# A change to a kernel

A Trainium2 kernel in Tile. Each change is traced through the code before it is run; then its result is given, and at the end why.

## The inputs

From the reference program:

~~~python
D_MODEL = 2048
BATCH = 1
SEQ = 256
DEPTH = 2
N_A_LAYERS = DEPTH // 2
N_B_LAYERS = DEPTH - N_A_LAYERS
EPS = 1e-6
SSM_EXPAND = 2
D_INNER = SSM_EXPAND * D_MODEL
SSM_HEAD_DIM = 64
SSM_HEADS = D_INNER // SSM_HEAD_DIM
SSM_GROUPS = 8
SSM_HEADS_PER_GROUP = SSM_HEADS // SSM_GROUPS
D_STATE = 128
CONV_WIDTH = 4
SSD_CHUNK = 128
D_BC = SSM_GROUPS * D_STATE
D_XBC = D_INNER + 2 * D_BC
D_IN_PROJ = D_INNER + D_XBC + SSM_HEADS
ATT_HEAD_DIM = 128
ATT_HEADS = D_MODEL // ATT_HEAD_DIM
D_ATT = ATT_HEADS * ATT_HEAD_DIM
Q_BLOCK = 128
FFN_MULT_OF = 256
D_FF = -(-8 * D_MODEL // (3 * FFN_MULT_OF)) * FFN_MULT_OF
kernel_name = 'yoco_mamba2_fox_hybrid'
_drawn_inputs = setup_inputs
def setup_inputs(seed: int = 0) -> dict:
    key = jax.random.key(seed)
    ks = jax.random.split(key, 24)
    f32 = jnp.float32
    def nrm(k, shape, scale):
        return jax.random.normal(k, shape, f32) * scale
    def gain(k, shape):
        return 1.0 + 0.02 * jax.random.normal(k, shape, f32)
    x = nrm(ks[0], (BATCH, SEQ, D_MODEL), 1.0)
    a_norm_w = gain(ks[1], (N_A_LAYERS, D_MODEL))
    a_in_proj = nrm(ks[2], (N_A_LAYERS, D_MODEL, D_IN_PROJ), D_MODEL ** -0.5)
    a_conv_w = nrm(ks[3], (N_A_LAYERS, CONV_WIDTH, D_XBC), CONV_WIDTH ** -0.5)
    a_conv_b = nrm(ks[4], (N_A_LAYERS, D_XBC), 0.02)
    dt0 = jnp.exp(jax.random.uniform(ks[5], (N_A_LAYERS, SSM_HEADS), f32, math.log(1e-3), math.log(1e-1)))
    a_dt_bias = dt0 + jnp.log(-jnp.expm1(-dt0))
    a_A_log = jnp.log(jax.random.uniform(ks[6], (N_A_LAYERS, SSM_HEADS), f32, 1.0, 16.0))
    a_D = 1.0 + 0.1 * jax.random.normal(ks[7], (N_A_LAYERS, SSM_HEADS), f32)
    a_gnorm_w = gain(ks[8], (N_A_LAYERS, D_INNER))
    a_out_proj = nrm(ks[9], (N_A_LAYERS, D_INNER, D_MODEL), D_INNER ** -0.5)
    kv_norm_w = gain(ks[10], (D_MODEL,))
    w_kvf = nrm(ks[11], (D_MODEL, 2 * D_ATT + ATT_HEADS), D_MODEL ** -0.5)
    b_f = jax.random.uniform(ks[12], (ATT_HEADS,), f32, 1.0, 4.0)
    k_norm_w = gain(ks[13], (ATT_HEAD_DIM,))
    b_norm_w = gain(ks[14], (N_B_LAYERS, D_MODEL))
    w_q = nrm(ks[15], (N_B_LAYERS, D_MODEL, D_ATT), D_MODEL ** -0.5)
    q_norm_w = gain(ks[16], (N_B_LAYERS, ATT_HEAD_DIM))
    w_o = nrm(ks[17], (N_B_LAYERS, D_ATT, D_MODEL), D_ATT ** -0.5)
    ffn_norm_w = gain(ks[18], (DEPTH, D_MODEL))
    w_gate_up = nrm(ks[19], (DEPTH, D_MODEL, 2 * D_FF), D_MODEL ** -0.5)
    w_down = nrm(ks[20], (DEPTH, D_FF, D_MODEL), D_FF ** -0.5)
    return {'x': x, 'a_norm_w': a_norm_w, 'a_in_proj': a_in_proj, 'a_conv_w': a_conv_w,
            'a_conv_b': a_conv_b, 'a_dt_bias': a_dt_bias, 'a_A_log': a_A_log, 'a_D': a_D,
            'a_gnorm_w': a_gnorm_w, 'a_out_proj': a_out_proj, 'kv_norm_w': kv_norm_w,
            'w_kvf': w_kvf, 'b_f': b_f, 'k_norm_w': k_norm_w, 'b_norm_w': b_norm_w,
            'w_q': w_q, 'q_norm_w': q_norm_w, 'w_o': w_o, 'ffn_norm_w': ffn_norm_w,
            'w_gate_up': w_gate_up, 'w_down': w_down}
def setup_inputs(seed=0):
    import zlib
    import numpy as np
    out = dict(_drawn_inputs(seed))
    spreads = {}
    factors = {'a_gnorm_w': 3.396,
     'kv_norm_w': 8.0,
     'k_norm_w': 8.0,
     'b_norm_w': 8.0,
     'q_norm_w': 8.0,
     'ffn_norm_w': 3.52}
    for name, (base, spread) in spreads.items():
        noise = np.random.default_rng([zlib.crc32(name.encode()), seed]).standard_normal(out[name].shape)
        drawn = base * np.exp(spread * noise) if base else spread * noise
        out[name] = jnp.asarray(drawn.astype(out[name].dtype))
    for name, factor in factors.items():
        out[name] = (out[name] * factor).astype(out[name].dtype)
    return out
~~~

## The kernel

This version passes the check below. Parts that the changes do not touch are left out, as marked.

~~~python
from collections import deque
from contextlib import ExitStack
import concourse.bass as bass
import concourse.tile as tile
from concourse import mybir
from concourse.masks import make_identity, make_upper_triangular
from concourse._compat import with_exitstack
F32 = mybir.dt.float32
F32R = mybir.dt.float32r
AF = mybir.ActivationFunctionType
ALU = mybir.AluOpType
AX = mybir.AxisListType
PSUM = bass.MemoryType.PSUM
DRAM = bass.MemoryType.DRAM
P = 128
T = 256
NT = T // P
DM = 2048
KD = DM // P
NB = 512
DI = 4096
G = 8
NH = 64
HPG = NH // G
HD = 64
DFF = 5632
NFB = DFF // NB
AH = 16
EPS = 1e-6
SCALE = 128.0 ** -0.5
BIG = 1e30
KT = 4
WOUT, DN0, DN1 = (4, 6), (3, 7), (3, 6, 9)
WARM = 9
RAW = 6
SPL = 4
PACE = (224, 6, 12)
LAT = 0.4
STEP = 1.3
AHEAD = (4.0, 4.0, 4.0)
C_AN, C_F0, C_KV, C_BN, C_F1 = 0, 16, 32, 48, 64
C_GN = 80
C_QW, C_KW = 112, 113
C_CW = 114
NCOLS = C_CW + 48 * 5
R_DTB, R_AL, R_D, R_BF = 0, 64, 128, 192
NROWS = 208
class Do(tuple):
    def __add__(self, other):
        return Do(tuple(self) + tuple(other))
def E(us):
    return Do((("E", us, None),))
def V(us):
    return Do((("V", us, None),))
def A(us, table=None):
    return Do((("A", us, table),))
def Q(us):
    return Do((("Q", us, None),))
EXP, SILU = "exp", "silu"
SYNC = object()
EVAC = object()
class Task:
    def __init__(self, gen, queue, ready=0.0):
        self.gen, self.queue, self.ready = gen, queue, ready
        self.done, self.evac, self.sync, self.on, self.last = False, False, False, None, "E"
class Flow:
    def __init__(self):
        self.urgent, self.mid, self.lazy = deque(), deque(), deque()
        self.at = {"E": 0.0, "A": 0.0, "V": 0.0, "Q": 0.0}
        self.table, self.current = None, None
    def spawn(self, gen, queue=None):
        q = self.urgent if queue is None else queue
        t = Task(gen, q, max(self.at["E"], self.current.ready if self.current else 0.0))
        q.append(t)
        return t
    def work(self, eng, us, ready=0.0, table=None):
        if table is not None and table != self.table:
            self.table = table
            us += 1.3
        self.at[eng] = max(self.at[eng], ready) + us
        return self.at[eng]
# ... lines 82 to 99 left out
    def waits(self, t):
        if t.on is not None and t.on.done:
            t.ready = max(t.ready, t.on.ready)
            t.on = None
        return t.on is not None
    def pump(self):
        for q, ahead in ((self.urgent, AHEAD[0]), (self.mid, AHEAD[1]), (self.lazy, AHEAD[2])):
            while q:
                t = q[0]
                now = self.at["E"]
                if t.done:
                    q.popleft()
                elif self.waits(t) or t.ready > now + (-LAT if t.sync else ahead):
                    break
                elif max(self.at["A"], self.at["V"]) > now + ahead:
                    return
                else:
                    self.advance(t)
    def finish_all(self, lazy=True):
        for q in (self.urgent, self.mid, self.lazy) if lazy else (self.urgent, self.mid):
            while q:
                self.finish(q[-1])
                q.popleft()
    def finish(self, t, evac=False):
        while not (t.evac if evac else t.done):
            first = t.queue[0]
            if first.done:
                t.queue.popleft()
            elif self.waits(first):
                self.finish(first.on)
            else:
                self.advance(first)
class Slot:
    def __init__(self, summed=False):
        self.tile, self.task, self.summed, self.sums, self.adder = None, None, summed, None, None
class Unit:
    def __init__(self, blk, kg, src, width, ks, step=2):
        self.blk, self.kg, self.src, self.width, self.ks = blk, kg, src, width, ks
        self.pieces = [list(range(a, min(a + step, len(ks)))) for a in range(0, len(ks), step)]
        self.raw, self.dead = None, False
class Sum:
    def __init__(self, one, other):
        self.one, self.other, self.tile, self.made = one, other, None, False
class Block:
    def __init__(self, xs, done, fills=None, wcol=None):
        self.xs, self.done, self.fills, self.wcol = xs, done, fills, wcol
        self.units, self.ps, self.task, self.after = [], None, None, None
class Cross:
    def __init__(self, left, right, parts, made):
        self.left, self.right, self.parts, self.made, self.ps = left, right, parts, made, {}
        self.order = "fdcaegb" if made else "dgacebf"
class Group:
    def __init__(self, cross, units, x, first, last):
        self.cross, self.units, self.x, self.first, self.last = cross, units, x, first, last
@with_exitstack
def kernel_body(ctx: ExitStack, tc: tile.TileContext, xT_d, x_d, cols_d, rows_d, wdt_d, win_d,
                     wout_d, gu0_d, dn0_d, wq_d, wk_d, wf_d, wv_d, wo_d, gu1_d, dn1_d, out_d):
    nc = tc.nc
    ctx.enter_context(tc.manual_schedule())
    const = ctx.enter_context(tc.tile_pool(name="const", bufs=1))
    slots = ctx.enter_context(tc.tile_pool(name="slots", bufs=15))
    wraw = ctx.enter_context(tc.tile_pool(name="wraw", bufs=RAW))
    wspl = ctx.enter_context(tc.tile_pool(name="wspl", bufs=SPL))
    work = ctx.enter_context(tc.tile_pool(name="work", bufs=4))
    phase = ctx.enter_context(tc.tile_pool(name="phase", bufs=1))
    small = ctx.enter_context(tc.tile_pool(name="small", bufs=4))
    acc = ctx.enter_context(tc.tile_pool(name="acc", bufs=4, space=PSUM))
    mis = ctx.enter_context(tc.tile_pool(name="mis", bufs=4, space=PSUM))
    dram = ctx.enter_context(tc.tile_pool(name="dram", bufs=1, space=DRAM))
    uid = [0]
    def nm(s):
        uid[0] += 1
        return f"{s}_{uid[0]}"
    def slot(shape, dtype=F32, name="sl"):
        return slots.tile(shape, dtype, tag="slot", name=nm(name))
    def bank(shape):
        return mis.tile(shape, F32, tag="mis", name=nm("mis"))
    def tok(name):
        return work.tile([P, NB], F32, tag="tok", name=nm(name))
    def tiny(width, name):
        return small.tile([P, width], F32, tag=f"{name}{width}", name=nm(name))
    flow = Flow()
    spawn = flow.spawn
    def split_hi(hi, src, scal=None):
        if scal is None:
            nc.scalar.copy(out=hi, in_=src)
        else:
            nc.scalar.activation(hi, src, AF.Copy, scale=scal)
    def split_lo(hi, lo, src, scal=None):
        if scal is None:
            nc.vector.tensor_tensor(out=lo, in0=src, in1=hi.bitcast(F32), op=ALU.subtract)
        else:
            nc.vector.scalar_tensor_tensor(out=lo, in0=src, scalar=scal, in1=hi.bitcast(F32),
                                           op0=ALU.mult, op1=ALU.subtract)
    def split(hi, lo, src, scal=None):
        split_hi(hi, src, scal)
        split_lo(hi, lo, src, scal)
    cols = const.tile([P, NCOLS], F32, name="cols")
    rows = const.tile([P, NROWS], F32, name="rows")
    nc.sync.dma_start(out=cols, in_=cols_d)
    table = const.tile([P, 8], F32, name="table")
    nc.vector.memset(table, 0.0)
    nc.scalar.copy(out=table, in_=table)
    ident = const.tile([P, P], F32, name="ident")
    make_identity(nc, ident)
    triu = const.tile([P, P], F32, name="triu")
    make_upper_triangular(nc, triu)
    ones = const.tile([P, P], F32, name="ones")
    nc.gpsimd.memset(ones, 1.0)
    mhalf = const.tile([P, 4], F32, name="mhalf")
    nc.gpsimd.memset(mhalf, -0.5)
    amask = const.tile([P, 2, P], F32, name="amask")
# ... lines 212 to 214 left out
    h = const.tile([P, NT, DM], F32, name="h")
    def col(i):
        return cols[:, i:i + 1]
    blocks = []
    sums = []
    def halves(b, kg, src, ks):
        w = src.rearrange("p (k n) -> p k n", n=NB)
        return [Unit(b, kg, w[:, 2 * i:2 * i + 2], NB, ks[i]) for i in range(2)]
    def wide(xs, src, done, fills=None, wcol=None):
        b = Block(xs, done, fills, wcol)
        for kg in range(len(xs)):
            b.units += halves(b, kg, src[kg], ([0, 1], [2, 3]))
        blocks.append(b)
    def narrow(xs, src, width, done, wcol=None):
        b = Block(xs, done, None, wcol)
        b.units.append(Unit(b, 0, src, width, list(range(KT * len(xs))), NB // width))
        blocks.append(b)
    def pair(xs, sources, done, fills, crossed, parts, made=False):
        both = [Block(xs, d, f) for d, f in zip(done, fills)]
        x = Cross(*both, parts, made)
        order, rights = [], []
        for kg in range(len(xs)):
            us = [halves(b, kg, src[kg], ([0, 2], [1, 3])) for b, src in zip(both, sources)]
            if kg in crossed:
                if not (made and kg > crossed[0]):
                    order += rights
                    rights = []
                (b11, b21), (b12, b22) = us
                if made:
                    c, a = Sum(b22.src, b12.src), Sum(b22.src, b21.src)
                    sums.extend((c, a))
                    first = {"f": b12, "d": b21, "c": Unit(None, kg, c, NB, [1, 3]),
                             "a": Unit(None, kg, a, NB, [1, 3]), "g": b11}
                else:
                    first = {"d": b21, "g": b11, "+": b22, "f": b12}
                order.append(Group(x, first, xs[kg], kg == crossed[0], kg == crossed[-1]))
            else:
                for b, u in zip(both, us):
                    b.units += u
                order += us[0]
                rights += us[1]
        if made and len(crossed) > 1:
            n = next(i for i in range(len(order) - 1, 0, -1) if isinstance(order[i], Group))
            both[0].after = order.pop(n)
            order.append(both[0].after)
        blocks.append(order + rights)
    def next_sum():
        new = next((v for v in sums if v.tile is None), None)
        old = next((v for v in sums if v.tile is not None and not v.made), None)
        if new is not None:
            new.tile = dram.tile([P, 2, NB], F32, name=nm("wsum"))
            nc.sync.dma_start(out=new.tile, in_=new.one)
        if old is not None:
            nc.gpsimd.dma_start(out=old.tile, in_=old.other, accum_op=ALU.add)
            old.made = True
    def slot_of(s):
        t = None
        while t is not s.task:
            t = s.task
            flow.finish(t)
        return s.tile
    def load(u, apart=False, before=None):
        u.raw = wraw.tile([P, len(u.ks), u.width], F32, tag="wraw", name=nm("wraw"))
        src = u.src
        if isinstance(src, Sum):
            while not src.made:
                next_sum()
            src = src.tile
        for js in u.pieces if apart else [range(len(u.ks))]:
            if before is not None:
                before([u.ks[j] for j in js])
            nc.sync.dma_start(out=u.raw[:, js[0]:js[-1] + 1, :], in_=src[:, js[0]:js[-1] + 1, :])
    def split_piece(u, js):
# ... lines 288 to 291 left out
        wcol = u.blk.wcol
        u.dead = js is u.pieces[-1]
        if u.width < NB:
            both = wspl.tile([P, n, 2, u.width], F32R, tag="whi", name=nm("whi"))
# ... lines 296 to 300 left out
        hi = wspl.tile([P, n, u.width], F32R, tag="whi", name=nm("whi"))
        lo = wspl.tile([P, n, u.width], F32R, tag="wlo", name=nm("wlo"))
        if wcol is None:
            split(hi, lo, raw)
        else:
            for i, j in enumerate(js):
                split(hi[:, i, :], lo[:, i, :], raw[:, i, :], col(wcol + u.kg * KT + u.ks[j]))
        return hi, lo, ready
    def split_cross(group, name):
        us = group.units
        def add(out, in0, in1):
            flow.work("V", 1.22, flow.at["E"])
            nc.vector.tensor_tensor(out=us[out].raw, in0=us[in0].raw, in1=us[in1].raw, op=ALU.add)
        if group.cross.made:
            place, dead = {"e": "c", "b": "c"}, {"f": "f", "c": "d", "a": "a", "g": "g", "b": "c"}
            early, late = {}, {"c": ("c", "c", "d"), "e": ("c", "c", "g")}
        else:
            place, dead = {"a": "d", "c": "+", "e": "d", "b": "+"}, {"c": "g", "e": "d", "b": "+", "f": "f"}
            early = {"g": ("+", "f", "+"), "c": ("d", "f", "d")}
            late = {"d": ("d", "d", "+"), "c": ("+", "g", "d")}
        src = us[place.get(name, name)].raw
        hi = wspl.tile([P, 2, NB], F32R, tag="whi", name=nm("whi"))
        lo = wspl.tile([P, 2, NB], F32R, tag="wlo", name=nm("wlo"))
        split_hi(hi, src)
        if name in early:
            add(*early[name])
        split_lo(hi, lo, src)
        ready = flow.work("V", 1.22, flow.work("A", 1.05, flow.at["E"]) + LAT)
        if name in late:
            add(*late[name])
        if name in dead:
            us[dead[name]].dead = True
        return hi, lo, ready
    def cross_step(group, name, parts):
        hi, lo, ready = parts
        flow.work("E", 0.0, ready)
        x, act = group.cross, group.x
        s = slot_of(act)
        if act.adder is not None:
# ... lines 340 to 345 left out
        ps = x.ps[name]
        def a_of(part, p):
            if name in "dgb":
                k, t = {"d": (1, 0), "g": (0, 0), "b": (0, 1)}[name]
                return s[:, part, 2 * p + k, t * P:(t + 1) * P]
            return act.sums[:, "acef".index(name), part, p, :]
# ... lines 352 to 363 left out
    def finish_block(b):
        b.task = spawn(b.done(b.ps))
        if b.fills is not None:
            b.fills.task = b.task
    def stream(pre_load, pre_split):
        pieces, units = [], []
        for b in blocks:
            for u in b.units if isinstance(b, Block) else b:
                if isinstance(u, Group):
                    pieces += [(u, n) for n in u.cross.order]
                    units += u.units.values()
                else:
                    pieces += [(u, ks) for ks in u.pieces]
                    units.append(u)
        parts = {}
        loaded, dead = [0], [0]
        def load_on():
            while dead[0] < len(units) and units[dead[0]].dead:
                dead[0] += 1
            while loaded[0] < min(dead[0] + RAW, len(units)):
                i = loaded[0]
                if i in pre_load:
                    pre_load[i]()
                pace = PACE[1] if i < PACE[0] else PACE[2]
                if i % pace == pace - 1:
                    next_sum()
                load(units[i], i == 0, load_x0 if i < 2 else None)
                loaded[0] += 1
        def split_to(n):
            for i in range(len(parts), min(n, len(pieces))):
                u, js = pieces[i]
                if i in pre_split:
                    pre_split[i]()
                parts[i] = split_cross(u, js) if isinstance(u, Group) else split_piece(u, js)
                load_on()
        load_on()
        split_to(SPL - 1)
        held = deque()
        for i, (u, ks) in enumerate(pieces):
# ... lines 403 to 422 left out
            if b.ps is None:
# ... lines 424 to 426 left out
                b.ps = [acc.tile([P, u.width], F32, tag="acc", name=nm("acc")) for _ in range(NT)]
# ... lines 428 to 446 left out
    def rsqrt_of(ss, n, width):
        ms = tiny(width, "ms")
        nc.vector.tensor_scalar(out=ms, in0=ss, scalar1=1.0 / n, scalar2=EPS, op0=ALU.mult, op1=ALU.add)
        r = tiny(width, "rs")
        nc.gpsimd.tensor_tensor(out=r, in0=ms, in1=mhalf[:, :width], op=ALU.pow)
        return r
    def sumsq(src, out1):
        nc.scalar.activation(tok("junk"), src, AF.Square, accum_out=out1)
    def to_slot(dst, src, wcol):
        s = dst.tile = slot([P, 2, KT, T], F32R, "xT")
        for half in range(2):
            ps = bank([P, 2, T])
            for f in range(2):
                for t in range(NT):
                    nc.tensor.transpose(ps[:, f, t * P:(t + 1) * P], src(t, 2 * half + f), ident)
            yield E(0.43)
            if wcol is None:
                split(s[:, 0, 2 * half:2 * half + 2, :], s[:, 1, 2 * half:2 * half + 2, :], ps)
                yield A(0.48) + V(0.6)
            else:
                for f in range(2):
                    k = 2 * half + f
                    split_hi(s[:, 0, k, :], ps[:, f, :], col(wcol + k))
                for f in range(2):
                    k = 2 * half + f
                    split_lo(s[:, 0, k, :], s[:, 1, k, :], ps[:, f, :], col(wcol + k))
                yield A(0.72) + V(0.8)
            if dst.summed:
                yield from sums_of(dst, half, ps, wcol)
    def sums_of(dst, half, ps, wcol):
        y = tok("y").rearrange("p (f t) -> p f t", t=T)
        for f in range(2):
            nc.scalar.activation(y[:, f], ps[:, f, :], AF.Copy, scale=col(wcol + 2 * half + f))
        yield A(0.9)
        yield from sums_from(dst, half, y)
    def sums_from(dst, half, y):
        if half == 0:
            dst.sums = slot([P, 4, 2, 2, P], F32R, "xS")
        s = tok("xsum").rearrange("p (n t) -> p n t", t=P)
        sub = ALU.subtract
        nc.vector.tensor_tensor(out=s[:, 0], in0=y[:, 1, P:], in1=y[:, 0, P:], op=sub)
        nc.vector.tensor_tensor(out=s[:, 1], in0=y[:, 1, :P], in1=y[:, 1, P:], op=sub)
        nc.vector.tensor_tensor(out=s[:, 2], in0=y[:, 1, :P], in1=s[:, 0], op=sub)
        nc.vector.tensor_tensor(out=s[:, 3], in0=y[:, 0, :P], in1=s[:, 2], op=sub)
        yield V(0.9)
        split(dst.sums[:, :, 0, half, :], dst.sums[:, :, 1, half, :], s)
        yield A(0.6) + V(0.6)
    def add_sums(dst):
        def run():
            if not dst.task.done:
                yield dst.task
            s = dst.tile
            for half in range(2):
                y = tok("y").rearrange("p (f t) -> p f t", t=T)
                part = [s[:, i, 2 * half:2 * half + 2, :].bitcast(F32) for i in range(2)]
                nc.vector.tensor_tensor(out=y, in0=part[0], in1=part[1], op=ALU.add)
                yield V(0.66)
                yield from sums_from(dst, half, y)
        dst.adder = spawn(run(), flow.lazy)
    def h_slot(dst, j, wcol):
        yield from to_slot(dst, lambda t, f: h[:, t, (4 * j + f) * P:(4 * j + f + 1) * P],
                           None if wcol is None else wcol + 4 * j)
    def softplus(v, n):
        tmp = tok("sp")
        av, u, z, z2 = (tmp[:, i * P:i * P + n] for i in range(4))
        nc.vector.scalar_tensor_tensor(out=av, in0=v, scalar=-1.0, in1=v, op0=ALU.mult, op1=ALU.max)
        nc.scalar.activation(u, av, AF.Exp, scale=-1.0)
        yield V(0.15) + A(0.15, EXP)
        nc.vector.tensor_scalar(out=av, in0=u, scalar1=2.0, scalar2=None, op0=ALU.add)
        nc.vector.reciprocal(out=av, in_=av)
        nc.vector.tensor_tensor(out=z, in0=u, in1=av, op=ALU.mult)
# ... lines 518 to 530 left out
    def of_h(j):
        return [[h[:, t, i * NB:(i + 1) * NB] for t in range(NT)] for i in (j, j + 1)]
    def tt(out, in0, in1, op=ALU.add):
        nc.vector.tensor_tensor(out=out, in0=in0, in1=in1, op=op)
        return V(0.66)
    def parts_to_h(j):
        def run(x):
            m, ((l0, l1), (r0, r1)), sub = x.ps, of_h(j), ALU.subtract
            v, w = tok("d"), tok("w")
            nc.scalar.copy(out=v, in_=m["d"])
            yield A(0.48)
            yield tt(l0, l0, v)
            yield tt(v, m["e"], v, sub)
            yield tt(w, m["a"], v)
            yield tt(v, m["c"], v, sub)
            yield tt(r0, r0, w)
            yield tt(w, w, m["c"], sub)
            yield tt(l1, l1, v)
            yield tt(r1, r1, w)
        return run
    def out_stage(xs, w_d, wcol, crossed, summed=(), later=()):
        ss = const.tile([P, NT, 4], F32, name=nm("ss"))
        nxt = [Slot(j in summed) for j in range(4)]
        r = [None]
        def done(j):
            def run(ps):
                for t in range(NT):
                    hb = h[:, t, j * NB:(j + 1) * NB]
                    yield tt(hb, hb, ps[t])
                yield EVAC
                nxt[j].task = spawn(take(j), flow.mid)
            return run
        def take(j):
            yield SYNC
            yield from h_slot(nxt[j], j, wcol)
            for t in range(NT):
                sumsq(h[:, t, j * NB:(j + 1) * NB], ss[:, t, j:j + 1])
                yield A(0.6)
            if j == 3:
                tot = tiny(NT, "tot")
                nc.vector.tensor_reduce(out=tot, in_=ss, axis=AX.X, op=ALU.add)
                r[0] = rsqrt_of(tot, DM, NT)
                for kg in later:
                    add_sums(nxt[kg])
        for j in (0, 2):
            pair(xs, w_d[j:j + 2], (done(j), done(j + 1)), nxt[j:j + 2], crossed, parts_to_h(j))
        return nxt, r
    def ffn_up(xs, r, gu_d, summed):
        acts = [Slot() for _ in range(NFB)]
        sub = ALU.subtract
        def parts(x):
            m = x.ps
            d, v, y, u = (tok(i) for i in ("d", "v", "y", "u"))
            x.part = d, y, v, u
            nc.scalar.copy(out=d, in_=m["d"])
            yield A(0.48)
            yield tt(v, m["e"], d, sub)
            yield tt(y, m["c"], v, sub)
        def parts_of_up(x):
            m, v, u = x.ps, *x.part[2:]
            yield tt(v, m["a"], v)
            yield tt(u, v, m["c"], sub)
        def gate(x, ps):
            for t, g in enumerate(x.part[:2]):
                yield tt(g, ps[t], g)
            yield EVAC
            yield from parts_of_up(x)
            for t, g in enumerate(x.part[:2]):
                nc.scalar.activation(g, g, AF.Silu, scale=r[0][:, t:t + 1])
                yield A(0.6, SILU)
        def up(x, ps, nb):
            g, s = x.part[:2], x.part[2:]
            for t in range(NT):
                yield tt(s[t], ps[t], s[t])
            yield EVAC
            for t in range(NT):
                nc.vector.scalar_tensor_tensor(out=s[t], in0=s[t], scalar=r[0][:, t:t + 1], in1=g[t], op0=ALU.mult, op1=ALU.mult)
                yield V(0.66)
            yield SYNC
            yield from to_slot(acts[nb], lambda t, f: s[t][:, f * P:(f + 1) * P], None)
            if nb == NFB - 1:
                for kg in summed:
                    add_sums(acts[kg])
        for nb in range(NFB):
            x = [None]
            def took(y, x=x):
                x[0] = y
                if xs[1].adder is not None:
                    flow.finish(xs[1].adder)
                return parts(y)
            pair(xs, gu_d[2 * nb:2 * nb + 2], (lambda ps, x=x: gate(x[0], ps), lambda ps, x=x, nb=nb: up(x[0], ps, nb)),
                 (None, acts[nb]), (1, 2) if 0 < nb < NFB - 1 else (2,), took, made=True)
        return acts
    ssm = phase.tile([P, 8, NH], F32, tag="c2", name="ssm")
    dt, a_t, acum = ssm[:, 0:2, :], ssm[:, 2:4, :], ssm[:, 4:6, :]
    aneg, ea = ssm[:, 6, :], ssm[:, 7, :]
    acT_d = dram.tile([NH, T], F32, name="acT_d")
    rstd = const.tile([P, NT], F32, name="rstd")
    xs1 = [Slot() for _ in range(4)]
    xraw = [None] * 4
    def load_x(kg):
        if kg % 2 == 0:
            xraw[kg] = slot([P, 2, KT, T], F32, "xraw")
            xraw[kg + 1] = xraw[kg]
        if kg > 0:
            nc.sync.dma_start(out=xraw[kg][:, kg % 2], in_=xT_d[:, kg * KT:(kg + 1) * KT, :])
    def load_x0(ks):
        nc.sync.dma_start(out=xraw[0][:, 0, ks[0]:ks[-1] + 1], in_=xT_d[:, ks[0]:ks[-1] + 1, :])
    def split_x(kg):
        def run():
            s = xs1[kg].tile = slot([P, 2, KT, T], F32R, "xT")
            for k in range(KT):
                split(s[:, 0, k, :], s[:, 1, k, :], xraw[kg][:, kg % 2, k, :], col(C_AN + kg * KT + k))
                yield A(0.4) + V(0.4)
        xs1[kg].task = spawn(run())
        return xs1[kg].task
    def stats():
        sq = [slot([P, 2, KT, T], F32, "sq") for _ in range(2)]
        for kg in range(4):
# ... lines 650 to 656 left out
        ps = bank([P, NT, 2])
# ... lines 658 to 665 left out
    def late_loads():
        nc.sync.dma_start(out=rows, in_=rows_d.partition_broadcast(P))
    x_v = x_d.rearrange("(t p) d -> p t d", p=P)
    def dt_done(psT):
        ps = yield from turn(psT, NH)
        for t in range(NT):
            for part, add in ((0, rows[:, R_DTB:R_DTB + NH]), (1, dt[:, t])):
                nc.vector.scalar_tensor_tensor(out=dt[:, t], in0=ps[:, t, part], scalar=rstd[:, t:t + 1],
                                               in1=add, op0=ALU.mult, op1=ALU.add)
        spawn(decay(), flow.mid)
        yield V(0.3)
    def turn(psT, n):
        raw = tok("nar")
        nc.scalar.copy(out=raw[:2 * n, :T], in_=psT)
        yield A(0.3)
        yield EVAC
        yield SYNC
        ps = bank([P, NT, 2, n])
        for t in range(NT):
            nc.tensor.transpose(ps[:, t].rearrange("p a n -> p (a n)"), raw[:2 * n, t * P:(t + 1) * P],
                                ident[:2 * n, :2 * n])
        yield E(0.2)
        return ps
# ... lines 689 to 718 left out
        for half in range(2):
# ... lines 720 to 742 left out
    btok = phase.tile([P, G, P], F32, tag="c4", name="btok")
    def bc_done(i):
        def run(ps):
            if i % 2 == 0:
                bc[i // 2] = slot([P, G, T], F32, "bc")
            dst = bc[i // 2][:, 4 * (i % 2):4 * (i % 2) + 4, :]
            yield stat[0]
            yield from conv_block(ps, 32 + 4 * i, dst)
            if i < 2:
                spawn(to_btok(i, dst), flow.mid)
        return run
    def to_btok(i, dst):
        yield SYNC
        pb = bank([P, 4, P])
        for f in range(4):
            nc.tensor.transpose(pb[:, f, :], dst[:, f, 0:P], ident)
        yield E(0.43)
        nc.scalar.copy(out=btok[:, 4 * i:4 * i + 4, :], in_=pb)
        yield A(0.5)
    xs_pair = [None] * 4
    def xs_of(g):
        return xs_pair[g // 2][:, g % 2]
    ssd_task = [None] * G
    def x_done(g):
        def run(ps):
            if g % 2 == 0:
                xs_pair[g // 2] = slot([P, 2, NT, NB], F32, "xs")
            xf = slot([P, 4, T], F32, "xf")
            yield from conv_block(ps, 4 * g, xf)
            spawn(x_back(g, xf), flow.mid)
        return run
    def x_back(g, xf):
        xg = xs_of(g)
        yield SYNC
        for t in range(NT):
            pt = bank([P, 4, P])
            for f in range(4):
                nc.tensor.transpose(pt[:, f, :], xf[:, f, t * P:(t + 1) * P], ident)
            yield E(0.43)
            nc.scalar.copy(out=xg[:, t], in_=pt.rearrange("p f q -> p (f q)"))
            yield A(0.5)
        ssd_task[g] = spawn(ssd(g), flow.lazy)
    def by_head(ap):
        return ap.rearrange("p (h d) -> p h d", d=HD)
    def per_head(ap):
        return ap.unsqueeze(2).to_broadcast([P, HPG, HD])
    def ssd(g):
# ... lines 790 to 808 left out
        cbm = phase.tile([P, NT, P], F32, tag="c15", name=nm("cbm"), bufs=4)
        nc.vector.tensor_tensor(out=cbm, in0=pc, in1=triu.unsqueeze(1).to_broadcast([P, NT, P]), op=ALU.mult)
        yield V(0.33)
        flow.current.ready = max(flow.current.ready, loaded)
# ... lines 813 to 851 left out
    ys = [Slot() for _ in range(G)]
    def z_done(g):
        def run(ps):
            if g >= 2:
                yield ys[g - 2].task
            zs = []
            for t in range(NT):
                z = tok("zs")
                nc.scalar.activation(z, ps[t], AF.Silu, scale=rstd[:, t:t + 1])
                zs.append(z)
                yield A(0.57, SILU)
            ys[g].task = spawn(gate_y(g, zs), flow.mid)
            if g == G - 1:
                for kg in WOUT:
                    add_sums(ys[kg])
        return run
    def gate_y(g, zs):
        yield ssd_task[g if g < 5 else G - 1]
        xg = xs_of(g)
        ssg = tiny(NT, "ssg")
        for t in range(NT):
            nc.vector.tensor_tensor(out=xg[:, t], in0=xg[:, t], in1=zs[t], op=ALU.mult)
            yield V(0.6)
        for t in range(NT):
            nc.scalar.activation(zs[t], xg[:, t], AF.Square, accum_out=ssg[:, t:t + 1])
            yield A(0.6)
        rg = rsqrt_of(ssg, NB, NT)
        yield V(0.08) + Q(0.96)
        for t in range(NT):
            nc.scalar.activation(xg[:, t], xg[:, t], AF.Copy, scale=rg[:, t:t + 1])
            yield A(0.6)
        yield SYNC
        yield from to_slot(ys[g], lambda t, f: xg[:, t, f * P:(f + 1) * P], C_GN + 4 * g)
    def load_h():
        for t in range(NT):
            nc.sync.dma_start(out=h[:, t], in_=x_v[:, t])
# ... lines 888 to 893 left out
        wide(xs1, win_d[4 + g], x_done(g))
    for g in range(G):
        wide(xs1, win_d[12 + g], z_done(g))
    xs2, r2 = out_stage(ys, wout_d, C_F0, WOUT, summed=(2,), later=(1,))
    act0 = ffn_up(xs2, r2, gu0_d, DN0)
    xsq, r3 = out_stage(act0, dn0_d, None, DN0)
    qT, kT, cub, oT = [None] * 2, [None] * 2, [None] * 2, [Slot() for _ in range(4)]
    at = {}
    def qk_done(j, wc, dst):
        def run(ps):
            if dst is qT and j == 0:
                r3sq = at["r3sq"] = phase.tile([P, NT], F32, tag="r3sq", name="r3sq")
                nc.vector.tensor_tensor(out=r3sq, in0=r3[0], in1=r3[0], op=ALU.mult)
                at["r3"] = phase.tile([P, NT], F32, tag="r3", name="r3")
                nc.vector.tensor_copy(out=at["r3"], in_=r3[0])
            if j % 2 == 0:
                dst[j // 2] = slot([P, 8, T], F32, "qkT")
            rr, r3sq = at["r3"], at["r3sq"]
            sqs = []
            for t in range(NT):
                sq = tok("sq")
                nc.scalar.activation(sq, ps[t], AF.Square)
                sqs.append(sq)
                yield A(0.48)
            rs = []
            for t in range(NT):
                s4 = tiny(4, "s")
                nc.vector.tensor_reduce(out=s4, in_=sqs[t].rearrange("p (h d) -> p h d", d=P), axis=AX.X, op=ALU.add)
                nc.vector.tensor_scalar(out=s4, in0=s4, scalar1=r3sq[:, t:t + 1], scalar2=None, op0=ALU.mult)
                rs.append(rsqrt_of(s4, P, 4))
                yield V(0.85) + Q(0.96)
            for t in range(NT):
                nc.vector.tensor_scalar(out=rs[t], in0=rs[t], scalar1=rr[:, t:t + 1], scalar2=None, op0=ALU.mult)
                nc.vector.tensor_tensor(out=sqs[t].rearrange("p (h d) -> p h d", d=P),
                                        in0=ps[t].rearrange("p (h d) -> p h d", d=P),
                                        in1=rs[t].unsqueeze(2).to_broadcast([P, 4, P]), op=ALU.mult)
                yield V(0.75)
            yield EVAC
            yield SYNC
            for t in range(NT):
                pt = bank([P, 4, P])
                for f in range(4):
                    nc.tensor.transpose(pt[:, f, :], sqs[t][:, f * P:(f + 1) * P], ident)
                yield E(0.43)
                nc.scalar.activation(dst[j // 2][:, 4 * (j % 2):4 * (j % 2) + 4, t * P:(t + 1) * P], pt, AF.Copy,
                                     scale=col(wc))
                yield A(0.57)
            if dst is kT:
                at["k", j].done, at["k", j].ready = True, flow.current.ready
            if dst is kT and j == 0:
                for i in (0, 2):
                    at["sm", i] = spawn(softmax(i), flow.lazy)
        return run
    def f_done(psT):
        ps = yield from turn(psT, AH)
        lf = phase.tile([P, NT, AH], F32, tag="lf", name="lf")
        cum = at["cum"] = phase.tile([P, NT, AH], F32, tag="cum", name="cum")
        for t in range(NT):
            for part, add in ((0, rows[:, R_BF:R_BF + AH]), (1, lf[:, t])):
                nc.vector.scalar_tensor_tensor(out=lf[:, t], in0=ps[:, t, part], scalar=at["r3"][:, t:t + 1],
                                               in1=add, op0=ALU.mult, op1=ALU.add)
        spawn(gates(lf, cum), flow.mid)
        yield V(0.2)
    def gates(lf, cum):
# ... lines 958 to 974 left out
        cuT_d = dram.tile([AH, T], F32, name="cuT_d")
# ... lines 976 to 980 left out
    PARTS = ((0, slice(0, P)), (1, slice(P, 3 * P)))
    def softmax(h0):
# ... lines 983 to 985 left out
        if h0 == 0:
            at["cm"] = phase.tile([P, 2, 3 * P], F32, tag="c4", name="cm")
# ... lines 988 to 1018 left out
        for hh in heads:
# ... lines 1020 to 1023 left out
            at["pT", hh] = phase.tile([P, 3, P], F32, tag="c15", name=nm("pT"), bufs=4)
            nc.scalar.copy(out=at["pT", hh], in_=pp[hh])
            yield A(0.37)
    def v_done(j):
        def run(ps):
            v = slot([P, NT, NB], F32, "v")
            for t in range(NT):
                nc.scalar.activation(v[:, t], ps[t], AF.Copy, scale=at["r3"][:, t:t + 1])
                yield A(0.57)
            oT[j].task = spawn(values(j, v), flow.mid)
            if j == 2:
                add_sums(oT[j])
        return run
    def values(j, v):
        s = oT[j].tile = slot([P, 2, KT, T], F32R, "oT")
        yield SYNC
        for i in range(4):
            hh = 4 * j + i
            yield at["sm", hh - hh % 2]
            yield SYNC
            pT = at["pT", hh]
            po = bank([P, T])
            vs = [v[:, t, i * P:(i + 1) * P] for t in range(NT)]
            nc.tensor.matmul(po[:, 0:P], lhsT=vs[0], rhs=pT[:, 0, :], start=True, stop=True)
            nc.tensor.matmul(po[:, P:T], lhsT=vs[0], rhs=pT[:, 1, :], start=True, stop=False)
            nc.tensor.matmul(po[:, P:T], lhsT=vs[1], rhs=pT[:, 2, :], start=False, stop=True)
            if hh % 2 == 1 and hh + 3 < AH:
                at["sm", hh + 3] = spawn(softmax(hh + 3), flow.lazy)
            yield E(0.64)
            split(s[:, 0, i, :], s[:, 1, i, :], po)
            yield A(0.4) + V(0.4)
    for j in range(4):
        at["k", j] = Task(None, None)
    for j in range(4):
        wide(xsq, wq_d[j], qk_done(j, C_QW, qT), wcol=C_BN)
    narrow(xsq, wf_d, AH, f_done, C_KV)
    for kind, j in ("k0", "v0", "k1", "v1", "k2", "k3", "v2", "v3"):
        j = int(j)
        if kind == "k":
            wide(xsq, wk_d[j], qk_done(j, C_KW, kT), wcol=C_KV)
        else:
            wide(xsq, wv_d[j], v_done(j), wcol=C_KV)
    xs4, r4 = out_stage(oT, wo_d, C_F1, (2,), summed=(2,), later=(1,))
    act1 = ffn_up(xs4, r4, gu1_d, DN1)
    out_v = out_d.rearrange("(t p) d -> p t d", p=P)
    def final(j):
        def run(ps):
            cs = slice(j * NB, (j + 1) * NB)
            for t in range(NT):
                nc.vector.tensor_tensor(out=h[:, t, cs], in0=h[:, t, cs], in1=ps[t], op=ALU.add)
                nc.sync.dma_start(out=out_v[:, t, cs], in_=h[:, t, cs])
                yield V(0.6)
        return run
# ... lines 1077 to 1091 left out
PAIRED = (0, 2, 1, 3)
def _blocks(w, order=(0, 1, 2, 3)):
    import numpy as np
    k, n = w.shape
    w = w.reshape(k // 512, KT, P, n // NB, NB)[:, order]
    return np.ascontiguousarray(w.transpose(3, 0, 2, 1, 4)).reshape(n // NB, k // 512, P, KT * NB)
def _narrow(w):
    import numpy as np
    k, n = w.shape
    return np.ascontiguousarray(w.reshape(k // P, P, n).transpose(1, 0, 2))
def _cols(v):
    return v.reshape(-1, P).T
# ... lines 1104 to 1115 left out
    def gu(w):
        g, u = _blocks(w[:, :DFF], PAIRED), _blocks(w[:, DFF:], PAIRED)
        return np.stack([g, u], axis=1).reshape(2 * NFB, 4, P, KT * NB)
# ... lines 1119 to 1137 left out
def kernel(**inputs):
# ... lines 1139 to 1145 left out
    for name, a in _layout(inputs).items():
        a = _np.ascontiguousarray(a)
        arrays[f"in_{name}_dram"] = a
        args.append(nc.dram_tensor(f"in_{name}_dram", a.shape, _mybir.dt.from_np(a.dtype), kind="ExternalInput").ap())
    args.append(nc.dram_tensor("out_0_dram", (T, DM), _mybir.dt.float32, kind="ExternalOutput").ap())
# ... lines 1151 to 1155 left out
~~~

## The check

Each version is built for the chip and then run in the instruction-level simulator with its race detector on. The run must end, and the outputs must be finite and agree with the reference within bounds. A version can fail by a data race, a semaphore race, a deadlock, NaN or inf, wrong values, a read of memory that it has not written, or a refusal by the build. The simulator fills memory that was never written with NaN and refuses most reads of bytes that still belong to an earlier tile. Tile gives a tile its slot at its first write; tiles of one tag take their slots in the order in which the code first writes them, while other ready work may be reordered; a deadlock over slots is found when the kernel is built. The race detector takes semaphore waits and drains, with what follows from them, as order. Queue order serves between TensorE's matmuls and transposes, except in the row-tile case below; on another engine it does not order a compute instruction's write after an earlier compute instruction's read, whatever the distance. It also counts as data races, when nothing orders them, two engines on one PSUM bank and 32-partition quadrant, reads included; two matmuls from different row tiles of one tiling mode into one bank and quadrant; and two Pool instructions in which different Q7 cores both read or both write the same 16 partitions, the cores being counted from each operand's start partition. A wait on an engine's compute instruction covers its earlier compute instructions. Most reads of SBUF or PSUM bytes last written under another tensor's name are refused, padding included.

## Change 1, to the kernel above

~~~diff
--- before.py
+++ after.py
@@ -30,11 +30,11 @@
 SCALE = 128.0 ** -0.5
 BIG = 1e30
 KT = 4
-WOUT, DN0, DN1 = (4, 6), (3, 7), (3, 6, 9)
+WOUT, DN0, DN1 = (2, 4, 6), (3, 7), (3, 5, 7, 9)
 WARM = 9
 RAW = 6
 SPL = 4
-PACE = (224, 6, 12)
+PACE = (24, 224, 6, 10)
 LAT = 0.4
 STEP = 1.3
 AHEAD = (4.0, 4.0, 4.0)
@@ -145,9 +145,9 @@
         self.xs, self.done, self.fills, self.wcol = xs, done, fills, wcol
         self.units, self.ps, self.task, self.after = [], None, None, None
 class Cross:
-    def __init__(self, left, right, parts, made):
-        self.left, self.right, self.parts, self.made, self.ps = left, right, parts, made, {}
-        self.order = "fdcaegb" if made else "dgacebf"
+    ORDER = "fdcaegb"
+    def __init__(self, left, right, parts):
+        self.left, self.right, self.parts, self.ps = left, right, parts, {}
 class Group:
     def __init__(self, cross, units, x, first, last):
         self.cross, self.units, self.x, self.first, self.last = cross, units, x, first, last
@@ -229,31 +229,29 @@
         b = Block(xs, done, None, wcol)
         b.units.append(Unit(b, 0, src, width, list(range(KT * len(xs))), NB // width))
         blocks.append(b)
-    def pair(xs, sources, done, fills, crossed, parts, made=False):
+    def pair(xs, sources, done, fills, crossed, parts):
         both = [Block(xs, d, f) for d, f in zip(done, fills)]
-        x = Cross(*both, parts, made)
+        x = Cross(*both, parts)
         order, rights = [], []
+        adjacent = len(crossed) > 1 and crossed[-1] == crossed[-2] + 1
         for kg in range(len(xs)):
             us = [halves(b, kg, src[kg], ([0, 2], [1, 3])) for b, src in zip(both, sources)]
             if kg in crossed:
-                if not (made and kg > crossed[0]):
+                if not (adjacent and kg == crossed[-1]):
                     order += rights
                     rights = []
                 (b11, b21), (b12, b22) = us
-                if made:
-                    c, a = Sum(b22.src, b12.src), Sum(b22.src, b21.src)
-                    sums.extend((c, a))
-                    first = {"f": b12, "d": b21, "c": Unit(None, kg, c, NB, [1, 3]),
-                             "a": Unit(None, kg, a, NB, [1, 3]), "g": b11}
-                else:
-                    first = {"d": b21, "g": b11, "+": b22, "f": b12}
+                c, a = Sum(b22.src, b12.src), Sum(b22.src, b21.src)
+                sums.extend((c, a))
+                first = {"f": b12, "d": b21, "c": Unit(None, kg, c, NB, [1, 3]),
+                         "a": Unit(None, kg, a, NB, [1, 3]), "g": b11}
                 order.append(Group(x, first, xs[kg], kg == crossed[0], kg == crossed[-1]))
             else:
                 for b, u in zip(both, us):
                     b.units += u
                 order += us[0]
                 rights += us[1]
-        if made and len(crossed) > 1:
+        if adjacent:
             n = next(i for i in range(len(order) - 1, 0, -1) if isinstance(order[i], Group))
             both[0].after = order.pop(n)
             order.append(both[0].after)
@@ -311,20 +309,12 @@
         def add(out, in0, in1):
             flow.work("V", 1.22, flow.at["E"])
             nc.vector.tensor_tensor(out=us[out].raw, in0=us[in0].raw, in1=us[in1].raw, op=ALU.add)
-        if group.cross.made:
-            place, dead = {"e": "c", "b": "c"}, {"f": "f", "c": "d", "a": "a", "g": "g", "b": "c"}
-            early, late = {}, {"c": ("c", "c", "d"), "e": ("c", "c", "g")}
-        else:
-            place, dead = {"a": "d", "c": "+", "e": "d", "b": "+"}, {"c": "g", "e": "d", "b": "+", "f": "f"}
-            early = {"g": ("+", "f", "+"), "c": ("d", "f", "d")}
-            late = {"d": ("d", "d", "+"), "c": ("+", "g", "d")}
+        place, dead = {"e": "c", "b": "c"}, {"f": "f", "c": "d", "a": "a", "g": "g", "b": "c"}
+        late = {"c": ("c", "c", "d"), "e": ("c", "c", "g")}
         src = us[place.get(name, name)].raw
         hi = wspl.tile([P, 2, NB], F32R, tag="whi", name=nm("whi"))
         lo = wspl.tile([P, 2, NB], F32R, tag="wlo", name=nm("wlo"))
-        split_hi(hi, src)
-        if name in early:
-            add(*early[name])
-        split_lo(hi, lo, src)
+        split(hi, lo, src)
         ready = flow.work("V", 1.22, flow.work("A", 1.05, flow.at["E"]) + LAT)
         if name in late:
             add(*late[name])
@@ -370,7 +360,7 @@
         for b in blocks:
             for u in b.units if isinstance(b, Block) else b:
                 if isinstance(u, Group):
-                    pieces += [(u, n) for n in u.cross.order]
+                    pieces += [(u, n) for n in Cross.ORDER]
                     units += u.units.values()
                 else:
                     pieces += [(u, ks) for ks in u.pieces]
@@ -384,8 +374,8 @@
                 i = loaded[0]
                 if i in pre_load:
                     pre_load[i]()
-                pace = PACE[1] if i < PACE[0] else PACE[2]
-                if i % pace == pace - 1:
+                pace = PACE[2] if i < PACE[1] else PACE[3]
+                if i >= PACE[0] and i % pace == pace - 1:
                     next_sum()
                 load(units[i], i == 0, load_x0 if i < 2 else None)
                 loaded[0] += 1
@@ -479,10 +469,10 @@
             nc.scalar.activation(y[:, f], ps[:, f, :], AF.Copy, scale=col(wcol + 2 * half + f))
         yield A(0.9)
         yield from sums_from(dst, half, y)
-    def sums_from(dst, half, y):
+    def sums_from(dst, half, y, s=None):
         if half == 0:
             dst.sums = slot([P, 4, 2, 2, P], F32R, "xS")
-        s = tok("xsum").rearrange("p (n t) -> p n t", t=P)
+        s = (tok("xsum") if s is None else s).rearrange("p (n t) -> p n t", t=P)
         sub = ALU.subtract
         nc.vector.tensor_tensor(out=s[:, 0], in0=y[:, 1, P:], in1=y[:, 0, P:], op=sub)
         nc.vector.tensor_tensor(out=s[:, 1], in0=y[:, 1, :P], in1=y[:, 1, P:], op=sub)
@@ -491,17 +481,21 @@
         yield V(0.9)
         split(dst.sums[:, :, 0, half, :], dst.sums[:, :, 1, half, :], s)
         yield A(0.6) + V(0.6)
-    def add_sums(dst):
+    def add_sums(dst, apart=True):
         def run():
             if not dst.task.done:
                 yield dst.task
             s = dst.tile
             for half in range(2):
-                y = tok("y").rearrange("p (f t) -> p f t", t=T)
+                if apart:
+                    y, x = (lambda c: (c[:, 0], c[:, 1]))(phase.tile([P, 2, NB], F32, tag="c4", name=nm("ysum")))
+                else:
+                    y, x = tok("y"), None
+                y = y.rearrange("p (f t) -> p f t", t=T)
                 part = [s[:, i, 2 * half:2 * half + 2, :].bitcast(F32) for i in range(2)]
                 nc.vector.tensor_tensor(out=y, in0=part[0], in1=part[1], op=ALU.add)
                 yield V(0.66)
-                yield from sums_from(dst, half, y)
+                yield from sums_from(dst, half, y, x)
         dst.adder = spawn(run(), flow.lazy)
     def h_slot(dst, j, wcol):
         yield from to_slot(dst, lambda t, f: h[:, t, (4 * j + f) * P:(4 * j + f + 1) * P],
@@ -548,7 +542,7 @@
             yield tt(l1, l1, v)
             yield tt(r1, r1, w)
         return run
-    def out_stage(xs, w_d, wcol, crossed, summed=(), later=()):
+    def out_stage(xs, w_d, wcol, crossed, summed=()):
         ss = const.tile([P, NT, 4], F32, name=nm("ss"))
         nxt = [Slot(j in summed) for j in range(4)]
         r = [None]
@@ -570,8 +564,6 @@
                 tot = tiny(NT, "tot")
                 nc.vector.tensor_reduce(out=tot, in_=ss, axis=AX.X, op=ALU.add)
                 r[0] = rsqrt_of(tot, DM, NT)
-                for kg in later:
-                    add_sums(nxt[kg])
         for j in (0, 2):
             pair(xs, w_d[j:j + 2], (done(j), done(j + 1)), nxt[j:j + 2], crossed, parts_to_h(j))
         return nxt, r
@@ -615,11 +607,9 @@
             x = [None]
             def took(y, x=x):
                 x[0] = y
-                if xs[1].adder is not None:
-                    flow.finish(xs[1].adder)
                 return parts(y)
             pair(xs, gu_d[2 * nb:2 * nb + 2], (lambda ps, x=x: gate(x[0], ps), lambda ps, x=x, nb=nb: up(x[0], ps, nb)),
-                 (None, acts[nb]), (1, 2) if 0 < nb < NFB - 1 else (2,), took, made=True)
+                 (None, acts[nb]), (1, 2) if 0 < nb < NFB - 1 else (2,), took)
         return acts
     ssm = phase.tile([P, 8, NH], F32, tag="c2", name="ssm")
     dt, a_t, acum = ssm[:, 0:2, :], ssm[:, 2:4, :], ssm[:, 4:6, :]
@@ -861,9 +851,10 @@
                 zs.append(z)
                 yield A(0.57, SILU)
             ys[g].task = spawn(gate_y(g, zs), flow.mid)
-            if g == G - 1:
+            if g >= G - 2:
                 for kg in WOUT:
-                    add_sums(ys[kg])
+                    if (kg < G - 2) == (g == G - 2):
+                        add_sums(ys[kg])
         return run
     def gate_y(g, zs):
         yield ssd_task[g if g < 5 else G - 1]
@@ -894,7 +885,7 @@
         wide(xs1, win_d[4 + g], x_done(g))
     for g in range(G):
         wide(xs1, win_d[12 + g], z_done(g))
-    xs2, r2 = out_stage(ys, wout_d, C_F0, WOUT, summed=(2,), later=(1,))
+    xs2, r2 = out_stage(ys, wout_d, C_F0, WOUT, summed=(1, 2))
     act0 = ffn_up(xs2, r2, gu0_d, DN0)
     xsq, r3 = out_stage(act0, dn0_d, None, DN0)
     qT, kT, cub, oT = [None] * 2, [None] * 2, [None] * 2, [Slot() for _ in range(4)]
@@ -1032,7 +1023,7 @@
                 yield A(0.57)
             oT[j].task = spawn(values(j, v), flow.mid)
             if j == 2:
-                add_sums(oT[j])
+                add_sums(oT[j], False)
         return run
     def values(j, v):
         s = oT[j].tile = slot([P, 2, KT, T], F32R, "oT")
@@ -1063,7 +1054,7 @@
             wide(xsq, wk_d[j], qk_done(j, C_KW, kT), wcol=C_KV)
         else:
             wide(xsq, wv_d[j], v_done(j), wcol=C_KV)
-    xs4, r4 = out_stage(oT, wo_d, C_F1, (2,), summed=(2,), later=(1,))
+    xs4, r4 = out_stage(oT, wo_d, C_F1, (2,), summed=(1, 2))
     act1 = ffn_up(xs4, r4, gu1_d, DN1)
     out_v = out_d.rearrange("(t p) d -> p t d", p=P)
     def final(j):
~~~

### Trace

1. The hunks in order.
 - Constants: `WOUT` (4,6) to (2,4,6); `DN1` (3,6,9) to (3,5,7,9); `PACE` gains a start index.
 - `Cross`: `made` and `order` go, replaced by the class constant `ORDER = "fdcaegb"`.
 - `pair`: every crossed group now takes DRAM sums for c and a; `adjacent` replaces `made`.
 - `split_cross`: the branch that made weight sums in `wraw` goes; `early` goes.
 - `stream`: pieces come from `Cross.ORDER`; `next_sum` starts at load 24.
 - `sums_from`/`add_sums`: `y` and `s` may lie in one `phase` tile, tag `c4`, [P, 2, 512].
 - `out_stage`: `later` goes; slot 1 is summed in `to_slot`.
 - `took`: the `flow.finish(xs[1].adder)` goes.
 - `z_done`: adders for 2 and 4 spawn at g = 6, for 6 at g = 7.
 - oT[2]'s adder keeps `tok`; `xs4` takes `summed=(1, 2)`.

2. Constants. Are the group positions legal? wout has 8 kg, so kg 7 stays ordinary after group 6. dn1 has 11, so kg 10 stays after group 9. Each pair still ends on ordinary left and right units.

3. `pair` ordering. For ffn (1,2), `adjacent` is 2 == 1+1, true: L0, R0, G1, L3, G2, R3, with `after` set to G2, as the old `made` rule gave. For (2,) it is false. For (2,4,6): 6 == 5 is false, giving L0 L1 R0 R1 G2 L3 R3 G4 L5 R5 G6 L7 R7. No group moves to the end, and both blocks end on units of their own.

4. Do the seven right-hand operands stay the same in the out stages? Old: `+` = b22+b12 for c; `d` = b21+b22 for a; then d = b12+b21+b22 for e; d plus g, written into `+`, gives all four for b. New: c is loaded as b22+b12, a as b22+b21; late c: c = c+d, three terms, for e; late e: c = c+g, four terms, for b. f = b12, d = b21, g = b11. The same sums. `parts_to_h` reads m["d"], m["e"], m["a"], m["c"], each produced before g and b.

5. `wraw` lifetime. Units load in order f, d, c, a, g, five against RAW = 6. d is dead at c, after its last reader, the late add. a dies at a, g at g (after late e has read it), c at b. `dead[0]` only moves over units already dead, so no buffer is given away early. The late add at c writes c after `split` has read it, and Tile tracks that dependency.

6. DRAM sums. `load` runs `while not src.made: next_sum()`, so a sum is always copied and accumulated before it is read, even with the late start at 24. The accumulate is issued from `nc.gpsimd`, which the Trainium skill's DMA page requires for accumulation; that page also warns that an accumulate beside another access loses data, and here Tile's semaphores order copy, accumulate and load on the same tile. `sums` is filled in the order in which the groups are built, which is stream order.

7. `c4` in `phase`, one buffer. Size: 2·512·4 = 4096 bytes; btok is 8·128·4 = 4096. No growth. Could `ysum` be written while btok is still to be read by a later-traced `ssd`? That would be a slot deadlock. Adders go to `flow.lazy`, the queue of `ssd`. z_done(6) first yields `ys[4].task`; gate_y(4) lies in mid behind x_back(7), which is queued by x_done(7) before any z_done. So x_back(7) is done and ssd(7) is already in lazy ahead of the adder. `pump` and `finish` only advance the queue's first task, so all btok readers are traced before. That closes it.

8. Half 1's `ysum` waits for half 0's: its last reader is the `split` issued before half 1 starts. Adders run one after another. `cm`, also `c4`, lives over all softmaxes; the only adder spawned in that span is oT[2]'s, which passes `False` and uses `tok`. act0's adders come before softmax(0) since dn0's groups need them; act1's come after every `values`, hence after the last softmax. The slice `c[:, 1]` is [P, 512], fitting `(n t)` with t = 128. Both halves are written before they are read.

9. Removed wait in `took`. It stopped an adder holding `tok` (4 buffers) beside the ffn's d, v, y, u. Now slot 1's sums are made inside `take(1)`. Can that task still hold y/xsum when `parts` starts? `cross_step` calls `slot_of`, which finishes a task fully; kg 1's act must also be finished for L1 or G1. In nb = 0 (crossed (2,)) take(1) precedes take(2) in mid, and G2's `slot_of(xs[2])` finishes it. `parts` needs G2's products. take(3) uses only `junk`, written and dropped. With d, v, y live that is four; u comes in `gate`, after kg 3's left unit. No cycle. In the out stage parts_to_h holds two toks and take holds at most two.

10. `slot` tag, 15 buffers of 8 KiB. At z: xs1 4, ys0–4 5, xs_pair[2..3] 2, two sums 2: 13. ys5 makes 14; gate_y(5) frees a pair: 13; ys6 14; ys7 15, by which time xs1's readers are traced. Sum 6 follows with xs1 free. wout: 8+3 = 11, plus nxt[0], nxt[1] and its sums: 14. ffn at pair 9: xs 4 + sums 2 + acts 0–8 = 15; acts[9] comes in pair 10, when sums[1] is past its last use: 4+1+10 = 15. dn0: 11+2+2 = 15. dn1: 11+4 = 15, and `final` takes no slot. Exact, but it fits.

11. Adders ready in time? G2 of wout reads sums spawned in z_done(6), before z_done(7) in urgent. For `kg = 6`, `(6 < 6) == False` holds at g = 7, and 2 and 4 match only at g = 6; each is spawned once. `ys[6].task` exists by then. G6 comes far later.

12. `mis` banks. Where x.ps is allocated is left out (`cross_step`). If it holds four `mis` banks from G2 to G6, a transpose queued in between would wait on later TensorE work. Before G2 stand L0, L1, R0, R1; ys[7] needs two SiLUs, six elementwise passes and two transpose steps by the printed costs, roughly half that stretch. The margin is smaller than before, and the printed lines show no failure.

13. Do unseen lines still read `x.made` or `x.order`? `cross_step` and `stream` are partly left out; nothing printed does.

14. Weighing. No certain fault was found. The riskiest new access is `ysum` in btok's buffer, closed by `dst.adder = spawn(run(), flow.lazy)` behind ssd(7). The remaining doubt is a slot or bank deadlock around the longer-held banks in wout. The forecast is a pass.

Verdict before the run: it passes the check (chance of passing: 80 in 100).

### Result

The version passed the check. It also gave the right result on a Trainium2 chip.

## Why change 1 passed

A near version deadlocked:

~~~text
DeadlockException: Deadlock detected!
Tile wraw_771_4421 (needed by I-4422, InstDMACopy from kernel.py::284) is waiting for a slot of tag 'wraw' of pool 'wraw' (bufs=6); all of that tag's slots are held by wraw_741_4262, wraw_744_4280, wraw_751_4304, wraw_754_4325, wraw_757_4345, wraw_760_4363.
Tile y_765_4404 (needed by I-4405, InstTensorTensor from kernel.py::492) is waiting for a slot of tag 'tok' of pool 'work' (bufs=4); all of that tag's slots are held by zs_709_4073, zs_710_4075, zs_747_4296, zs_748_4298.
If the tiles on a line above must be live at the same time, raise bufs= for their tag or give some of them another tag.
  line 1138, in kernel: with _tile.TileContext(nc) as tc:
~~~

From that version to this one:

~~~diff
--- before.py
+++ after.py
@@ -470,8 +470,8 @@
         yield A(0.9)
         yield from sums_from(dst, half, y)
-    def sums_from(dst, half, y):
+    def sums_from(dst, half, y, s=None):
         if half == 0:
             dst.sums = slot([P, 4, 2, 2, P], F32R, "xS")
-        s = tok("xsum").rearrange("p (n t) -> p n t", t=P)
+        s = (tok("xsum") if s is None else s).rearrange("p (n t) -> p n t", t=P)
         sub = ALU.subtract
         nc.vector.tensor_tensor(out=s[:, 0], in0=y[:, 1, P:], in1=y[:, 0, P:], op=sub)
@@ -482,5 +482,5 @@
         split(dst.sums[:, :, 0, half, :], dst.sums[:, :, 1, half, :], s)
         yield A(0.6) + V(0.6)
-    def add_sums(dst):
+    def add_sums(dst, apart=True):
         def run():
             if not dst.task.done:
@@ -488,9 +488,13 @@
             s = dst.tile
             for half in range(2):
-                y = tok("y").rearrange("p (f t) -> p f t", t=T)
+                if apart:
+                    y, x = (lambda c: (c[:, 0], c[:, 1]))(phase.tile([P, 2, NB], F32, tag="c4", name=nm("ysum")))
+                else:
+                    y, x = tok("y"), None
+                y = y.rearrange("p (f t) -> p f t", t=T)
                 part = [s[:, i, 2 * half:2 * half + 2, :].bitcast(F32) for i in range(2)]
                 nc.vector.tensor_tensor(out=y, in0=part[0], in1=part[1], op=ALU.add)
                 yield V(0.66)
-                yield from sums_from(dst, half, y)
+                yield from sums_from(dst, half, y, x)
         dst.adder = spawn(run(), flow.lazy)
     def h_slot(dst, j, wcol):
@@ -1020,5 +1024,5 @@
             oT[j].task = spawn(values(j, v), flow.mid)
             if j == 2:
-                add_sums(oT[j])
+                add_sums(oT[j], False)
         return run
     def values(j, v):
~~~

The tightest place is the `tok` tag of `work`, four buffers, once the adders for 2 and 4 are spawned at g = 6, while `z_done` and `gate_y` still hold `zs` tiles. Each `z_done` takes two, and `gate_y` keeps them until its Square pass, so two blocks in flight can fill the tag.

The near version took `y = tok("y")` in `add_sums`. Its message shows `y_765_4404` waiting while all four buffers are held by `zs_709`, `zs_710`, `zs_747` and `zs_748`, two pairs. The other line shows a weight load, `wraw_771_4421`, waiting with all six `wraw` buffers held. A `zs` pair is freed only after the Vector and Scalar passes of its `gate_y`, and `gate_y(5)` to `gate_y(7)` first yield `ssd_task[G - 1]`. That task stands ahead of the adders in `flow.lazy`, and `pump` can go on from it to an adder without going back to `flow.mid`. So the write of `y` can come in the code before those passes, which then stand behind it on Vector. The weight load would be a consequence: a `wraw` buffer is freed by a `split`, whose Vector half also comes later in the code. The message prints only the holders; this order is inferred from the code.

In this version `phase.tile([P, 2, NB], F32, tag="c4", name=nm("ysum"))` carries both `y` and the scratch `s`, so these adders ask for no `tok` buffer. The tag's earlier holder there is `btok`, read by `ssd`, queued ahead in `flow.lazy`. oT[2]'s adder passes `False`, since `cm` holds `c4` then.

The rule, that a tile waits until a slot of its tag is released, comes from the message.

The trace in hindsight. The deciding work is step 7, with step 8: the adder's buffer is `c4`, free of `btok`'s readers by queue order. The trace never counted `zs` against the four `tok` buffers from z_done(6) on, where the near version broke; step 9 counts `tok` only for the ffn and out stage.

Step 10's "ys7 15" is an upper count: `gate_y(g)` reads `xs_of(g)`, pair g // 2, so gate_y(5) frees pair 2 and gate_y(7) pair 3, and the two sums and xs1 overlap only in part. Its other totals hold as sums.

Steps 12 and 13 rest on left-out lines of `cross_step` and `stream`, step 12 also on a guess of time. The pass settles both for the simulator, and the reported chip run agrees.

To carry over. When a helper task is spawned earlier, count the buffers of every tag it takes against the tasks alive at the new spawn point, and for a borrowed tag check that its earlier holder's readers are queued first.
